# A change to a kernel

A Trainium2 kernel in raw Bass. Each change is traced through the code before it is run; then its result is given, and at the end why.

## The inputs

From the reference program:

~~~python
D_MODEL = 2048
BATCH = 1
SEQ = 256
DEPTH = 1
CHUNK = 64
D_MIX = D_MODEL
D_LRU = D_MIX // 2
N_LRU_HEADS = 8
LRU_HEAD_DIM = D_LRU // N_LRU_HEADS
D_SC = D_MIX - D_LRU
N_SC_GROUPS = 16
SC_GROUP_DIM = D_SC // N_SC_GROUPS
LRU_CONV_W = 4
SC_CONV_W = 3
RG_C = 8.0
D_FF = 5632
EPS = 1e-6
D_IN = 2 * D_LRU + 3 * D_SC
kernel_name = "hybrid_rglru_shortconv_macaron_block"
_drawn_inputs = setup_inputs
def setup_inputs(seed: int = 0) -> dict:
    key = jax.random.key(seed)
    ks = jax.random.split(key, 32)
    f32 = jnp.float32
    def nrm(k, shape, fan_in):
        return jax.random.normal(k, shape, f32) * (fan_in ** -0.5)
    def gain(k, shape):
        return 1.0 + 0.05 * jax.random.normal(k, shape, f32)
    L = DEPTH
    u = jax.random.uniform(ks[20], (L, D_LRU), f32, 0.9, 0.999)
    a0 = u ** (1.0 / RG_C)
    lam = jnp.log(a0) - jnp.log1p(-a0)
    return {
        "x": jax.random.normal(ks[0], (BATCH, SEQ, D_MODEL), f32),
        "ffn1_pre_g": gain(ks[1], (L, D_MODEL)),
        "ffn1_w_gate": nrm(ks[2], (L, D_MODEL, D_FF), D_MODEL),
        "ffn1_w_up": nrm(ks[3], (L, D_MODEL, D_FF), D_MODEL),
        "ffn1_w_down": nrm(ks[4], (L, D_FF, D_MODEL), D_FF),
        "ffn1_post_g": gain(ks[5], (L, D_MODEL)),
        "mix_pre_g": gain(ks[6], (L, D_MODEL)),
        "w_in": nrm(ks[7], (L, D_MODEL, D_IN), D_MODEL),
        "lru_conv_w": nrm(ks[8], (L, LRU_CONV_W, D_LRU), LRU_CONV_W),
        "lru_conv_b": 0.01 * jax.random.normal(ks[9], (L, D_LRU), f32),
        "lru_w_r": nrm(ks[10], (L, N_LRU_HEADS, LRU_HEAD_DIM, LRU_HEAD_DIM), LRU_HEAD_DIM),
        "lru_b_r": 0.01 * jax.random.normal(ks[11], (L, N_LRU_HEADS, LRU_HEAD_DIM), f32),
        "lru_w_i": nrm(ks[12], (L, N_LRU_HEADS, LRU_HEAD_DIM, LRU_HEAD_DIM), LRU_HEAD_DIM),
        "lru_b_i": 0.01 * jax.random.normal(ks[13], (L, N_LRU_HEADS, LRU_HEAD_DIM), f32),
        "lru_lambda": lam,
        "sc_conv_w": nrm(ks[14], (L, SC_CONV_W, D_SC), SC_CONV_W),
        "w_out": nrm(ks[15], (L, D_MIX, D_MODEL), D_MIX),
        "mix_post_g": gain(ks[16], (L, D_MODEL)),
        "ffn2_pre_g": gain(ks[17], (L, D_MODEL)),
        "ffn2_w_gate": nrm(ks[18], (L, D_MODEL, D_FF), D_MODEL),
        "ffn2_w_up": nrm(ks[19], (L, D_MODEL, D_FF), D_MODEL),
        "ffn2_w_down": nrm(ks[21], (L, D_FF, D_MODEL), D_FF),
        "ffn2_post_g": gain(ks[22], (L, D_MODEL)),
    }
def setup_inputs(seed=0):
    import zlib
    import numpy as np
    out = dict(_drawn_inputs(seed))
    spreads = {}
    factors = {'lru_conv_b': 3.309, 'lru_b_r': 64.0, 'lru_b_i': 52.549, 'ffn2_post_g': 3.577}
    for name, (base, spread) in spreads.items():
        noise = np.random.default_rng([zlib.crc32(name.encode()), seed]).standard_normal(out[name].shape)
        drawn = base * np.exp(spread * noise) if base else spread * noise
        out[name] = __import__('jax').numpy.asarray(drawn.astype(out[name].dtype))
    for name, factor in factors.items():
        out[name] = (out[name] * factor).astype(out[name].dtype)
    return out
~~~

## The kernel

This version passes the check below. Parts that the changes do not touch are left out, as marked.

~~~python
import concourse.bass as bass
from concourse import mybir
from contextlib import ExitStack
import math
P = 128
TOK = 2
W = 512
GK = 2
SLOTS = 4
EPS = 1e-6
def hybrid_block_kernel(nc, x, f1_pre, f1_wg, f1_wu, f1_wd, f1_post, mix_pre, w_in, conv_w, conv_b,
                        w_r, b_r, w_i, b_i, lam, sc_w, w_out, mix_post, f2_pre, f2_wg, f2_wu, f2_wd,
                        f2_post, out):
    f32, f32r = mybir.dt.float32, mybir.dt.float32r
    ALU, ACT, AX = mybir.AluOpType, mybir.ActivationFunctionType, mybir.AxisListType
    ds = bass.ds
    D, F = f1_wg.shape[1], f1_wg.shape[2]
# ... lines 18 to 22 left out
    KD, KF = D // P, F // P
    MC = W // P
    NC = D // W
    FC = F // W
    JC = DL // W
    GP, GF = KD // GK, KF // GK
# ... lines 29 to 37 left out
    before, uses, last_use, count = [], [], [None] * SLOTS, [0] * SLOTS
# ... lines 39 to 43 left out
    class Place:
# ... lines 45 to 48 left out
        def count(self, j):
            return self.it * self.stride + (self.g0 + j + 1)
# ... lines 51 to 62 left out
    SEVEN = [(2, 4, 6)] + [(0, 2, 3, 4, 6) if c % 2 else (0, 2, 4, 6) for c in range(1, HALVES)]
# ... lines 64 to 88 left out
    DU = GF - SLOTS
    NU = GF + DU
    KK = list(range(GF)) + [GF - 2, GF - 1]
    for k in range(SLOTS, GF - 2, 2):
        KK += [k + 1, k]
    DS = tuple(g for g, k in enumerate(KK) if k % 2 == 0 and (SLOTS + 2 if g < GF else SLOTS) <= k < GF - 2)
    ND, NF_D = len(DS), (GF - 2 - SLOTS) // 2
    N1, N5, N6, N7, N2, N4, N3, N8 = range(8)
    S1, S2, S4, D1 = range(4)
# ... lines 98 to 108 left out
    with ctx:
        def sb(name, shape, dt=f32):
            return ctx.enter_context(nc.sbuf_tensor(name, shape, dt))
        def sem(name):
            return ctx.enter_context(nc.semaphore(name))
        ring_at = (nc.sbuf_base + 31) // 32 * 32
        raw = sb("raw", [P, SLOTS, GK, W])
        w_hi = sb("w_hi", [P, SLOTS, GK, W], f32r)
        w_lo = sb("w_lo", [P, SLOTS, GK, W], f32r)
        xT_hi = sb("xT_hi", [P, KD, T], f32r)
        xT_lo = sb("xT_lo", [P, KD, T], f32r)
        resid = sb("resid", [P, TOK, D])
        gpost = sb("gpost", [P, D])
        act_g = sb("act_g", [P, TOK, W])
        hid = sb("hid", [P, TOK, W])
        hid_x = sb("hid_x", [P, TOK, W])
        ident = sb("ident", [P, P])
        NB = 2 * KD + (TAPS_A + 4 + TAPS_B) * HEADS
        small_a = sb("small_a", [KD, P])
        small_b = sb("small_b", [NB, P])
        cst = sb("cst", [P, KD + NB])
        sums = sb("sums", [P, 2, TOK, NC + 1])
# ... lines 131 to 136 stand in the diff
        sp8n = sb("sp8n", [P, HEADS])
        line = 512
        first = (nc.sbuf_base + 31) // 32 * 32
        region_at = first + (ring_at - first) % line
        region_size = 4 * 2 * KF * T
        sb("region", [P, (region_at - first + region_size) // 4])
# ... lines 143 to 186 left out
        def d_bank(g, n):
            return bank(n if g >= GF else (n + 4) % 8)
# ... lines 189 to 215 left out
        ps = ctx.enter_context(nc.psum_tensor("ps", [P, 8 * W], f32))
        XP, HD = 4, 6
        def bank(n, width=W, start=0):
            if isinstance(n, int):
                return ps[:, n * W + start:n * W + start + width]
            return ps[:, ds(n * W + start, width)]
        def columns(n, width=W):
            return slice(n * width, n * width + width) if isinstance(n, int) else ds(n * width, width)
        def part(t):
            return slice(t * P, t * P + P)
        raw_full = [sem(f"raw_full{s}") for s in range(SLOTS)]
        hi_ready = sem("hi_ready")
        lo_ready = sem("lo_ready")
        w_used = sem("w_used")
        tok0_done = sem("tok0_done")
        x_in = [sem(f"x_in{k}") for k in range(TOK * NC)]
        table_in = sem("table_in")
        small_a_in, small_b_in = sem("small_a_in"), sem("small_b_in")
        heads_in, gpost_in = sem("heads_in"), sem("gpost_in")
        pool_set = sem("pool_set")
        pads_set = sem("pads_set")
        small_xp = sem("small_xp")
        cst_ready = sem("cst_ready")
        sq_done = sem("sq_done")
# ... lines 240 to 245 stand in the diff
        blk_hi = sem("blk_hi")
        blk_lo = sem("blk_lo")
        blk_sq = sem("blk_sq")
        tot_pre, mean_pre = sem("tot_pre"), sem("mean_pre")
# ... lines 250 to 264 left out
        tanh_done = sem("tanh_done")
        a_done = sem("a_done")
        sqrt_done = sem("sqrt_done")
        y_ready = sem("y_ready")
# ... lines 269 to 274 stand in the diff
        pair_used = sem("pair_used")
        unit_hi, unit_lo = sem("unit_hi"), sem("unit_lo")
        unit_used = sem("unit_used")
        sums_done = sem("sums_done")
# ... lines 279 to 287 left out
        resid_kept, resid_back = sem("resid_kept"), sem("resid_back")
        d_full = [sem(f"d_full{n}") for n in range(4)]
        d_hi_done, d_lo_done, d_used = sem("d_hi_done"), sem("d_lo_done"), sem("d_used")
# ... lines 291 to 299 left out
        rest_added = sem("rest_added")
        kept_out = sem("kept_out")
# ... lines 302 to 318 left out
        def d_count(f, p):
            return NU * f + p + 1
# ... lines 321 to 348 left out
        BLOCKS = [(0, 0), (0, 1), (1, 0), (1, 1), (0, 2), (0, 3), (1, 2), (1, 3)]
        NBLK = len(BLOCKS)
        CONV_W, CONV_B, B_R, B_I, LAM, SC_W = (
            3 * KD + HEADS * n for n in (0, TAPS_A, TAPS_A + 1, TAPS_A + 2, TAPS_A + 3, TAPS_A + 4))
        HI_FIRST = ("split:0 hi:0 split:1 hi:1 split:2 split:3 hi:2 hi:3 split:4 hi:4 split:5 hi:5 "
                    "split:6 split:7 hi:6 hi:7")
# ... lines 355 to 364 stand in the diff
        PHASE = ("up1", "in", "up2")
        Z = [(kind, jc) for kinds in (("gate", "lru"), ("c", "x", "b")) for jc in range(JC) for kind in kinds]
        Z_COL = {kind: n * DL for n, kind in enumerate(("lru", "gate", "b", "c", "x"))}
        NZ = len(Z)
# ... lines 369 to 376 left out
        def _(sync):
# ... lines 378 to 382 left out
            def load_gain(g, first=0, end=D):
                sync.dma_start(gpost[:, first:end], g[:, first:end].broadcast_to([P, end - first])).then_inc(gpost_in, 16)
# ... lines 385 to 398 left out
            def ffn(f):
                up, down = starts[f"up{f + 1}"], starts[f"down{f + 1}"]
                w_gate, w_up, w_down = ffn_w[f]
                for j in range(GP):
                    load_chunk(Place(up), w_gate, 0, [j])
                    for k in (X_LOADS[j] if f == 0 else ()):
                        t, c = BLOCKS[k]
                        sync.dma_start(resid[:, t, columns(c)], x_v[:, t, columns(c)]).then_inc(x_in[k], 16)
                if f == 0:
                    load_small_b()
                for j in range(GP):
                    load_chunk(Place(up + GP), w_up, 0, [j])
                    if f == 1 and j == 3:
                        sync.wait_ge(resid_new, 2 * NBLK)
                        sync.dma_start(keep, resid[:]).then_inc(resid_kept, 16)
# ... lines 414 to 418 left out
                for g in range(NU):
                    if g < 4:
                        sync.wait_ge(unit_used, unit_count(f, (0, HALVES - 1), 4 + g))
                    else:
                        sync.wait_ge(d_used, d_count(f, g - 4))
# ... lines 424 to 433 left out
                    else:
                        sync.dma_start(b.rearrange("p (k n) c -> p k (n c)", k=GK),
                                       w_down[:, k:k + GK, first:first + 2 * W]).then_inc(d_full[g % 4], 16)
                pl = Place(down)
                for j in range(2 * SLOTS):
                    if j < SLOTS:
                        if j % 2 == 0:
                            sync.wait_ge(d_used, d_count(f, NU - 4 + j // 2))
# ... lines 442 to 445 left out
                    if j == SLOTS - 1:
                        for t in range(TOK):
                            sync.dma_start(resid[:, t], keep[:, t] if f else x_v[:, t]).then_inc(resid_back, 16)
                        sync.wait_ge(d_used, d_count(f, DS[-1]))
                        load_gain((f1_post, f2_post)[f], 2 * W)
            def load_half(f, w, q):
                it, c = q
                for p in range(GP):
                    if c == 0 and p < 4:
                        old = Place(starts[f"up{f + 1}"])
                        if p >= 2:
                            sync.wait_ge(lo_ready, old.count(2 * GP - 7 + 2 * p))
                        elif p == 0:
                            sync.wait_ge(blk_sq, NBLK * (2 * f + 1))
# ... lines 460 to 466 left out
                    if seven(q, p):
# ... lines 468 to 472 left out
                        sync.dma_start(raw_u[:, B12], w[:, GK * p + 1, cols(1, 1)]).then_inc(pair_raw[p], 16)
                    if q[1] or p >= 4:
                        sync.wait_ge(unit_used, unit_count(f, q, p - 4))
                    if seven(q, p):
                        sync.dma_start(raw_u[:, B21:B22 + 1].rearrange("p n c -> p (n c)"),
                                       w[:, GK * p, cols(0, 2)]).then_inc(unit_raw[p % 4], 16)
                        sync.dma_start(raw_u[:, B11], w[:, GK * p + 1, cols(0, 1)]).then_inc(unit_raw[p % 4], 16)
                    else:
                        sync.dma_start(raw_u.rearrange("p (k n) c -> p k (n c)", k=GK),
                                       w[:, GK * p:GK * p + GK, cols(0, 2)]).then_inc(unit_raw[p % 4], 16)
# ... lines 483 to 485 left out
            for q, (kind, jc) in enumerate(Z):
                for j in range(GP):
                    if (q, j) in HEADS_LOAD:
                        m, w = HEADS_LOAD[q, j]
                        sync.wait_ge(w_used, starts["in"])
                        sync.dma_start(w_ri[:, m], w[0].rearrange("h d e -> d h e")).then_inc(heads_in, 16)
                    elif (q, j) == (3, 0):
                        sync.wait_ge(fg_done, TOK * NC)
                        load_gain(mix_post)
                    load_chunk(Place(starts["in"] + GP * q), w_in_v, Z_COL[kind] // W + jc, [j])
            load_chunk(Place(starts["out"]), w_out_v, 0, range(GP))
# ... lines 497 to 520 stand in the diff
                    pool.wait_ge(hi_ready, pl.count(j))
                    pool.wait_ge(lo_ready, pl.count(j - 1))
                    s = pl.slot(j)
                    pool.tensor_tensor(w_lo[:, s], raw[:, s], w_hi[:, s].bitcast(f32), ALU.subtract
                                       ).then_inc(lo_ready, 1)
            def pre(r):
                pool.wait_ge(mean_pre, r + 1)
                pool.tensor_tensor(rstd[:, 1, :], mean[:, 1, :], power[:], ALU.pow).then_inc(rstd_pre, 1)
            def forms(f):
                for k, (t, c) in enumerate(BLOCKS):
                    pool.wait_ge(blk_lo, NBLK * 2 * f + k + 1)
                    tiles = slice(MC * c, MC * c + MC)
                    pool.tensor_tensor(x32[:, tiles, part(t)], xT_hi[:, tiles, part(t)].bitcast(f32),
                                       xT_lo[:, tiles, part(t)].bitcast(f32), ALU.add).then_inc(x32_done, 1)
                pool.wait_ge(x32_done, NBLK * (f + 1))
                def form(name, p):
                    return xf32[:, FORM[p, name]:FORM_END:6, 1]
# ... lines 538 to 540 left out
                pool.tensor_tensor(form("D1", 0), tile(0, 1, 0), tile(0, 1, 1), ALU.subtract).then_inc(form_sum, 1)
                pool.tensor_tensor(xf32[:, FORM[0, "D2"], 1], x32[:, 0, part(0)], x32[:, 0, part(1)], ALU.subtract
                                   ).then_inc(form_sum, 1)
                pool.tensor_tensor(form("D1", 1), tile(1, 1, 0), tile(1, 1, 1), ALU.subtract).then_inc(form_sum, 1)
                pre(2 * f)
                pool.tensor_tensor(form("D2", 1), tile(1, 0, 0), tile(1, 0, 1), ALU.subtract).then_inc(form_sum, 1)
                pool.tensor_tensor(form("S1", 0), tile(0, 1, 1), tile(0, 0, 1), ALU.add).then_inc(form_sum, 1)
                pool.wait_ge(form_sum, base + 5)
                pool.tensor_tensor(form("S2", 0), form("S1", 0), tile(0, 1, 0), ALU.subtract).then_inc(form_sum, 1)
                pair_sum(f, 0, 2)
                pool.wait_ge(form_sum, base + 6)
                pool.tensor_tensor(form("S4", 0), tile(0, 0, 0), form("S2", 0), ALU.subtract).then_inc(form_sum, 1)
                def one(name):
                    return xf32[:, FORM[3, name], 1]
                pool.tensor_tensor(one("S1"), x32[:, 7, part(1)], x32[:, 6, part(1)], ALU.add).then_inc(form_sum, 1)
                pool.wait_ge(form_sum, base + 8)
                pool.tensor_tensor(one("S2"), one("S1"), x32[:, 7, part(0)], ALU.subtract).then_inc(form_sum, 1)
                pool.wait_ge(form_sum, base + 9)
                pool.tensor_tensor(one("S4"), x32[:, 6, part(0)], one("S2"), ALU.subtract).then_inc(form_sum, 1)
            def pair_sum(f, q, p):
                first = W + 2 * W * (q // 2)
                pool.wait_ge(pair_raw[p], pair_count(f, (0, q), p))
                pool.dma_start(unit(u_raw, p)[:, B12], ffn_w[f][q % 2][:, GK * p + 1, first:first + W],
                               accum_op=ALU.add).then_inc(unit_sum[p], 16)
# ... lines 565 to 569 left out
            def down_pairs(f):
                for g in DS:
                    if u1_by_dve(f, g):
                        continue
                    n, first = pair_sem(f, g), 2 * W * (g // GF)
                    pool.wait_ge(d_b12[n], d_pairs(f, g))
                    pool.dma_start(d_raw[d_place(g)][:, B12], ffn_w[f][2][:, GK * KK[g] + 1, first:first + W],
                                   accum_op=ALU.add).then_inc(d_pair_sum(f, g)[0], 16)
# ... lines 578 to 594 stand in the diff
            act.dma_start(small_a[:], f1_pre[0].rearrange("(k p) -> k p", p=P)).then_inc(small_a_in, 16)
            act.wait_ge(pool_set, 1)
            sc.activation(act_g[:, 0, 0:1], power[:, 0:1], ACT.Copy).then_inc(table_in, 1)
            act.wait_ge(table_in, 1)
            def split(pl, j):
                s = pl.slot(j)
                act.wait_ge(raw_full[s], pl.loaded(j))
# ... lines 602 to 619 stand in the diff
                for m in range(MC):
                    f = MC * c + m
                    ins = sc.activation(xT_hi[:, f, part(t)], bank(2 * c + t, P, m * P), ACT.Copy,
                                        scale=cst[:, r * KD + f:r * KD + f + 1])
                ins.then_inc(blk_hi, 1)
            def block_squares(r, j):
                for k in (2 * j, 2 * j + 1):
                    t, c = BLOCKS[k]
                    if r:
                        act.wait_ge(resid_new, NBLK * (r - 1) + k + 1)
                    if k or r:
                        act.wait_ge(blk_sq, NBLK * r + k)
                    sc.activation(act_g[:, t], resid[:, t, columns(c)], ACT.Square,
                                  accum_out=sums[:, 1, t, c:c + 1]).then_inc(blk_sq, 1)
# ... lines 634 to 643 left out
            def hidden_copy(f, r, src, first, t):
                act.wait_ge(hid_xp, r)
                tiles = slice(first, first + MC) if isinstance(first, int) else ds(first, MC)
                sc.copy(hT32[:, tiles, part(t)], bank(src).rearrange("p (m q) -> p m q", q=P)).then_inc(hT_out, 1)
# ... lines 648 to 656 left out
            def form_hi_of(f, *ns):
                for n in ns:
                    act.wait_ge(form_sum, NF * f + n + 1)
                    sc.copy(xf[:, FORMS[n], 0], xf32[:, FORMS[n], 1]).then_inc(form_hi, 1)
            FORMS_AT = {GP + 5: (0, 1), GP + 6: (2,), GP + 7: (3,)}
            def first_chunks(f):
                pl = Place(starts[f"up{f + 1}"])
                for j in range(GP, 2 * GP):
                    if j < GP + 4:
                        block_squares(2 * f, j - GP)
                    if f == 0 and j == GP + 6:
                        act.wait_ge(lam_neg, 1)
                        sc.activation(soft[:, 1], soft[:, 0], ACT.Sigmoid).then_inc(lam_sig, 1)
                    split(pl, j)
                    form_hi_of(f, *FORMS_AT.get(j, ()))
                act.wait_ge(w_used, pl.count(GP - 1))
                act.wait_ge(rstd_pre, 1 + 2 * f)
                for t in range(TOK):
                    sc.activation(act_g[:, t], bank(t), ACT.Silu, scale=rstd[:, 1, t:t + 1]).then_inc(silu_done, 1)
# ... lines 676 to 678 left out
            def half_hi(f, q, p):
                act.wait_ge(unit_raw[p % 4], raw_count(f, q, p))
                if q[1] == 0 and p < 2:
                    act.wait_ge(w_used, Place(starts[f"up{f + 1}"]).count(2 * GP - 3 + 2 * p))
                if seven(q, p):
                    act.wait_ge(unit_sum[p], pair_count(f, q, p))
                sc.copy(unit(u_hi, p), unit(u_raw, p)).then_inc(unit_hi, 1)
# ... lines 686 to 747 left out
            def summed_chunks(g0, n_groups, hook):
                with act.Fori(0, NC - 1) as it:
                    pl = Place(g0 + n_groups, it, n_groups)
                    for j in range(n_groups):
                        if j == hook:
                            act.wait_ge(w_used, pl.count(-1))
# ... lines 754 to 756 left out
            def ffn(f):
# ... lines 758 to 794 left out
                for c in range(2):
                    for t in range(TOK):
                        act.wait_ge(rest_added, TOK * NC * f + TOK * c + t + 1)
# ... lines 798 to 800 left out
                for g in DS[ND - NF_D:]:
                    down_sums_hi(f, g)
                    if g < NU - 1:
# ... lines 804 to 806 left out
                for j in range(SLOTS):
                    split(last, j)
                first_sum_out(f, 1)
                for j in range(SLOTS, 2 * SLOTS):
                    split(last, j)
                act.wait_ge(rest_ready, 8 * (f + 1))
                for c in range(2):
                    act.wait_ge(fg_done, TOK * NC * 2 * f + TOK * (c + 1))
# ... lines 815 to 822 stand in the diff
                else:
                    act.wait_ge(d_used, d_count(f, DS[ND - NF_D - 1]))
                sc.copy(rest_of[pair][:, 0, 0], d_bank(GF * pair, N1)).then_inc(n1_out, 1)
            def form_hi_of_down(f, n, late=False):
                act.wait_ge(d_form, 8 * f + 4 * late + n + 1)
                sc.copy(xg[:, D_FORMS[late], n, 0], xg32[:, D_FORMS[late], n, 1]).then_inc(d_form_hi, 1)
            def down_hi(f, p):
# ... lines 830 to 833 left out
                elif p in DS:
                    act.wait_ge(*d_pair_sum(f, p))
                sc.copy(d_hi[n][:], d_raw[n][:]).then_inc(d_hi_done, 1)
            def down_sums_hi(f, p):
                act.wait_ge(d_sums, 2 * ds_count(f, p))
                if p > DS[0]:
                    act.wait_ge(d_used, d_count(f, ds_before(p)))
                sc.copy(dsum_hi[:], dsum[:]).then_inc(dsum_hi_done, 1)
            def z_scale(q):
                act.wait_ge(w_used, starts["in"] + GP * (q + 1))
# ... lines 844 to 850 left out
            def z_take(q):
# ... lines 852 to 855 left out
                for h in range(2):
                    src = bank(XP + h).rearrange("p (m q) -> p m q", q=T)
                    dst = slice(2 * h, 2 * h + 2)
                    if kind == "gate":
                        sc.activation(gl[jc][:, dst], src, ACT.Gelu_apprx_tanh).then_inc(z_taken, 1)
                    elif kind == "lru":
                        sc.copy(xpad[:, dst, pad:], src).then_inc(z_taken, 1)
                    else:
                        sc.copy(cc[:, dst], src).then_inc(z_taken, 1)
            def gates(jc, what, ms):
                for m in ms:
                    hd = jc * MC + m
                    if what == "sigmoid":
# ... lines 869 to 872 left out
                        sc.activation(ii[:, m], bank(HD + m % 2, T, T), ACT.Sigmoid,
                                      bias=cst[:, B_I + hd:B_I + hd + 1]).then_inc(head_sig, 1)
                    elif what == "exp":
                        act.wait_ge(head_sig, hd + 1)
                        sc.activation(aa[:, m], rr[:, m], ACT.Exp, scale=sp8n[:, hd:hd + 1]).then_inc(a_done, 1)
                    else:
                        act.wait_ge(a_done, hd + 1)
                        sc.activation(rr[:, m], rr[:, m], ACT.Tanh, scale=sp4[:, hd:hd + 1]).then_inc(tanh_done, 1)
                if what == "root":
                    act.wait_ge(tanh_done, MC * (jc + 1))
                    sc.activation(bb[:], rr[:], ACT.Sqrt).then_inc(sqrt_done, 1)
# ... lines 884 to 892 left out
            def mixer_steps(q, j):
# ... lines 894 to 899 left out
                for jc, what, ms in GATES.get((q, j), ()):
                    gates(jc, what, ms)
                if (q, j) in Y_PART:
                    n = Y_PART[q, j]
                    act.wait_ge(y_ready, n + 1)
                    sc.copy(hT_hi[:, MC * n:MC * n + MC, :], yy[:]).then_inc(y_hi, 1)
            ffn(0)
            hand_over(1)
            for q in range(1, NZ):
                for j in range(GP):
                    mixer_steps(q, j)
                    split(Place(starts["in"] + GP * q), j)
            for j in range(GP):
                mixer_steps(NZ, j)
                split(Place(starts["out"]), j)
# ... lines 915 to 921 stand in the diff
            steps = [0]
            def chain(ins):
                steps[0] += 1
                ins.then_inc(step, 1)
                dve.wait_ge(step, steps[0])
            def split(pl, j):
                s = pl.slot(j)
                dve.wait_ge(hi_ready, pl.count(j))
                ve.tensor_tensor(w_lo[:, s], raw[:, s], w_hi[:, s].bitcast(f32), ALU.subtract
                                 ).then_inc(lo_ready, 1)
            def gain_bank(d, n, t):
                dve.wait_ge(sq_done, n * TOK + (TOK * NC * d + t + 1))
                dve.wait_ge(gpost_in, 16 * ((1, 3, 4)[d] + (d != 1 and n >= 2)))
# ... lines 935 to 944 stand in the diff
                    dve.wait_ge(resid_back, 32 * (d // 2 + 1))
                    if c < 2:
                        dve.wait_ge(kept_out, 2 * TOK * (d // 2) + TOK * c + t + 1)
                dve.wait_ge(fg_done, TOK * NC * d + TOK * c + t + 1)
                ve.scalar_tensor_tensor(out=resid[:, t, columns(c)], in0=bank(2 * c + t),
                                        scalar=rstd[:, 0, t:t + 1], in1=resid[:, t, columns(c)],
                                        op0=ALU.mult, op1=ALU.add).then_inc(resid_new, 1)
            def block_lo(r, k):
                t, c = BLOCKS[k]
                dve.wait_ge(blk_hi, NBLK * r + k + 1)
                for m in range(MC):
                    f = MC * c + m
                    ins = ve.scalar_tensor_tensor(out=xT_lo[:, f, part(t)], in0=bank(2 * c + t, P, m * P),
                                                  scalar=cst[:, r * KD + f:r * KD + f + 1],
                                                  in1=xT_hi[:, f, part(t)].bitcast(f32),
                                                  op0=ALU.mult, op1=ALU.subtract)
# ... lines 961 to 967 stand in the diff
                        split(pl, n)
                    elif what == "lo":
# ... lines 970 to 977 stand in the diff
                        update(r - 1, n, *BLOCKS[n])
            def pre_norm(r):
                dve.wait_ge(blk_sq, NBLK * (r + 1))
                ve.reduce_sum(tot[:, 1, :], sums[:, 1, :, 0:NC], axis=AX.X).then_inc(tot_pre, 1)
                dve.wait_ge(tot_pre, r + 1)
                ve.tensor_scalar(mean[:, 1, :], tot[:, 1, :], 1 / D, EPS, ALU.mult, ALU.add).then_inc(mean_pre, 1)
            def hidden(f):
                dve.wait_ge(w_used, starts[f"up{f + 1}"] + 2 * GP)
                dve.wait_ge(silu_done, TOK * (f + 1))
                for t in range(TOK):
                    ve.scalar_tensor_tensor(out=hid[:, t], in0=bank(2 + t), scalar=rstd[:, 1, t:t + 1],
                                            in1=act_g[:, t], op0=ALU.mult, op1=ALU.mult).then_inc(hid_done, 1)
            def pair_hidden(f, q, t):
                dve.wait_ge(act_ready, lin(q, 1, TOK * PAIRS * f + t))
                dve.wait_ge(evac, lin(q, EVAC, EVAC * (HALVES * f + 1)))
                ve.scalar_tensor_tensor(out=half(q)[t][:], in0=half(q)[t][:], scalar=rstd[:, 1, t:t + 1],
                                        in1=half((0, 0))[t][:], op0=ALU.mult, op1=ALU.mult).then_inc(pair_hid, 1)
# ... lines 995 to 1113 left out
            def ffn(f):
# ... lines 1115 to 1160 left out
                for c in range(2):
                    for t in range(TOK):
                        add_rest(f, t, c)
                down_lo(f, GF + 1)
                for c in range(2):
                    for t in range(TOK):
                        gain_bank(2 * f, c, t)
                down_lo(f, GF + 2)
                for g in DS[ND - NF_D:]:
                    down_sums(f, g)
                    down_lo(f, g)
                    down_sums_lo(f, g)
                    if g < NU - 1:
                        down_lo(f, g + 1)
                last = Place(down)
# ... lines 1176 to 1181 stand in the diff
                    add_rest(f, t, 2)
                for t in range(TOK):
                    gain_bank(2 * f, 2, t)
            def down_form(f, n, late=False):
                units = D_FORMS[late]
                def tile(k, t):
                    first = GK * (SLOTS + 2 * units.start) + k
                    return hT32[:, first:first + 2 * GK * (units.stop - units.start - 1) + 1:2 * GK, part(t)]
                def form(m):
                    return xg32[:, units, m, 1]
# ... lines 1192 to 1212 left out
            def down_lo(f, p):
                n = d_place(p)
                dve.wait_ge(d_hi_done, d_count(f, p))
# ... lines 1216 to 1218 left out
            def down_sums(f, p):
                b = d_raw[d_place(p)]
                dve.wait_ge(d_full[p % 4], d_loaded(f, p))
                if u1_by_dve(f, p):
                    dve.wait_ge(d_b12[pair_sem(f, p)], d_pairs(f, p))
                    ve.tensor_tensor(b[:, B12], b[:, B12], b[:, B11], ALU.add).then_inc(d_u1, 1)
# ... lines 1225 to 1227 left out
                if p == GF + 3:
                    dve.wait_ge(fg_done, TOK * NC * 2 * f + 2 * TOK)
                elif p > DS[0]:
                    dve.wait_ge(d_used, d_count(f, ds_before(p)))
# ... lines 1232 to 1238 left out
            def down_rest(f, pair):
# ... lines 1240 to 1245 left out
                ve.tensor_tensor(n12, total(N6), n11, ALU.add).then_inc(rest_ready, 1)
# ... lines 1247 to 1252 left out
            def add_rest(f, t, c):
                pl = Place(starts[f"down{f + 1}"])
                dve.wait_ge(rest_ready, 8 * f + 4 * (c // 2 + 1))
                if c < 2:
                    if c + t < 2:
                        dve.wait_ge(pair_done, 3 * f + 2 * c + t + 1)
                    else:
# ... lines 1260 to 1269 stand in the diff
                s, q, neg, w, w2 = (soft[:, n] for n in range(5))
                if what == "lambda":
                    dve.wait_ge(small_xp, 2)
                    ve.tensor_copy(cst[:, KD:], bank(7, NB)).then_inc(cst_ready, 1)
                    dve.wait_ge(cst_ready, 2)
                    lam_t = cst[:, LAM:LAM + HEADS]
                    chain(ve.tensor_scalar(neg, lam_t, -1.0, None, ALU.mult))
                    ve.tensor_tensor(s, lam_t, neg, ALU.min).then_inc(lam_neg, 1)
                elif what == "series":
                    dve.wait_ge(lam_sig, 1)
                    chain(ve.tensor_scalar(w, q, -1.0, 2.0, ALU.mult, ALU.add))
                    chain(ve.reciprocal(w, w))
                    chain(ve.tensor_tensor(w, w, q, ALU.mult))
                    chain(ve.tensor_tensor(w2, w, w, ALU.mult))
# ... lines 1284 to 1314 left out
            def lru(jc, what):
# ... lines 1316 to 1327 left out
                else:
                    if jc:
                        dve.wait_ge(y_lo, jc)
                    ve.tensor_tensor(yy[:], yc[:], gl[jc][:], ALU.mult).then_inc(y_ready, 1)
            def z_take(q):
# ... lines 1333 to 1340 left out
                for h in range(2):
                    src = bank(XP + h).rearrange("p (m q) -> p m q", q=T)
                    dst = slice(2 * h, 2 * h + 2)
                    if kind == "x":
                        ve.tensor_tensor(xpad[:, dst, pad:], src, cc[:, dst], ALU.mult).then_inc(z_taken, 1)
                    else:
                        ve.tensor_tensor(yy[:, dst], src, yc[:, dst], ALU.mult).then_inc(z_taken, 1)
# ... lines 1348 to 1383 left out
            for q in range(1, NZ):
                for j in range(GP):
                    mixer_steps(q, j)
                    split(Place(starts["in"] + GP * q), j)
            for j in range(GP):
                mixer_steps(NZ, j)
                split(Place(starts["out"]), j)
# ... lines 1391 to 1411 stand in the diff
                for t in range(TOK):
                    last = products(pl, j, hi, lo, GK * jk, t, banks[t], jk == 0, jk == n_groups - 1)
                last.then_inc(w_used, 1)
            def last_groups(pl, j0, hi, lo, n_groups, banks, at_group=None, r=None):
                for t in range(TOK):
                    for j in range(j0, n_groups):
                        if r and t == 1 and j == j0 + 2:
                            block_transpose(r, 0)
                        if t == 0:
                            if at_group:
                                at_group(j)
                            pe.wait_ge(lo_ready, pl.count(j))
                        last = products(pl, j, hi, lo, GK * j, t, banks[t], j == 0, j == n_groups - 1)
                        if t == TOK - 1:
                            last.then_inc(w_used, 1)
                    if t == 0:
                        last.then_inc(tok0_done, 1)
            def block_transpose(r, k):
                t, c = BLOCKS[k]
                if r:
                    pe.wait_ge(resid_new, NBLK * (r - 1) + k + 1)
# ... lines 1433 to 1438 left out
            def first_chunk(r):
                pl = Place(starts[PHASE[r]])
                def mm(k, h):
                    t, c = BLOCKS[k]
                    j = 2 * c + h
                    pe.wait_ge(lo_ready, pl.count(j))
                    pe.wait_ge(blk_lo, NBLK * r + k + 1)
                    last = products(pl, j, xT_hi, xT_lo, GK * j, t, bank(t), j == 0, j == GP - 1)
                    if t == TOK - 1:
                        last.then_inc(w_used, 1)
# ... lines 1449 to 1486 left out
            def three(dst, xs, hi, lo, start, stop):
                te.matmul(dst, xs[0], hi, start=start, stop=False)
                te.matmul(dst, xs[0], lo, start=False, stop=False)
                return te.matmul(dst, xs[1], hi, start=False, stop=stop)
            def half_unit(f, q, p):
                c = q[1]
                a12, a22, a11, a21 = ((xT_hi[:, 2 * p + k, part(t)], xT_lo[:, 2 * p + k, part(t)])
                                      for k in range(2) for t in range(2))
                def form(name):
                    n = FORM[p, name]
                    return xf[:, n, 0], xf[:, n, 1]
# ... lines 1498 to 1507 left out
                if not seven(q, p):
                    end = p == GP - 1
# ... lines 1510 to 1521 left out
                first, end = p == SEVEN[c][0], p == SEVEN[c][-1]
# ... lines 1523 to 1571 left out
            def ffn(f):
                up, down = starts[f"up{f + 1}"], starts[f"down{f + 1}"]
                first_chunk(2 * f)
                if f == 0:
                    pe.wait_ge(small_b_in, 16 * 8)
                    te.transpose(bank(7, NB), small_b[:], ident[0:NB, 0:NB]).then_inc(small_xp, 1)
# ... lines 1578 to 1601 left out
            def down_unit(f, g):
                k0, first, last_of_pair = GK * KK[g], g in (0, GF), g == GF - 1
                a12, a22, a11, a21 = ((hT_hi[:, k0 + k, part(t)], hT_lo[:, k0 + k, part(t)])
                                      for k in range(GK) for t in range(TOK))
                b21, b22, b11, b12 = ((d_hi[d_place(g)][:, b], d_lo[d_place(g)][:, b]) for b in (B21, B22, B11, B12))
                def plain(n, x1, b1, x2, b2):
                    three(d_bank(g, n), x1, *b1, first, False)
                    last = three(d_bank(g, n), x2, *b2, False, last_of_pair)
                    if last_of_pair:
                        last.then_inc(pair_done, 1)
                    return last
                pe.wait_ge(d_lo_done, d_count(f, g))
                if g not in DS:
                    plain(N2, a11, b11, a12, b21)
# ... lines 1616 to 1622 stand in the diff
                def form(n):
                    m = (KK[g] - SLOTS) // 2
                    return xg[:, m, n, 0], xg[:, m, n, 1]
                def sum_of(b):
                    return dsum_hi[:, b], dsum_lo[:, b]
                if g == DS[0]:
                    pe.wait_ge(hT_out, ROUNDS * (f + 1))
                    pe.wait_ge(d_form_lo, 8 * f + 4)
                elif g == DS[ND - NF_D - 1]:
                    pe.wait_ge(d_form_lo, 8 * f + 8)
                elif first:
                    pe.wait_ge(fg_done, TOK * NC * 2 * f + 2 * TOK)
                last = three(d_bank(g, N1), a11, *b11, first, end)
# ... lines 1636 to 1642 stand in the diff
                if end:
                    last.then_inc(n6_done, 1)
                last = three(d_bank(g, N7), form(D1), *sum_of(V3), first, end)
                if end:
                    last.then_inc(n7_done, 1)
                three(d_bank(g, N4), a22, *sum_of(V4), False, False).then_inc(d_used, 1)
            def down_last(f, pl, r):
                for j in range(SLOTS):
                    pe.wait_ge(lo_ready, pl.count(j))
                    for t in range(TOK):
# ... lines 1653 to 1665 stand in the diff
                        last.then_inc(tok0_done, 1)
            def z_transpose(q):
                pe.wait_ge(z_out, TOK * (q + 1))
                if q:
                    pe.wait_ge(z_taken, 2 * q)
                for t in range(TOK):
                    for m in range(MC):
                        last = te.transpose(bank(XP + m // 2, P, (m % 2) * T + t * P),
                                            hid[:, t, m * P:m * P + P], ident[:])
# ... lines 1675 to 1690 left out
            te.transpose(bank(6, KD), small_a[:], ident[0:KD, 0:KD]).then_inc(small_xp, 1)
# ... lines 1692 to 1738 left out
~~~

## The check

Each version is built for the chip and then run in the instruction-level simulator with its race detector on. The run must end, and the outputs must be finite and agree with the reference within bounds. A version can fail by a data race, a semaphore race, a deadlock, NaN or inf, wrong values, a read of memory that it has not written, or a refusal by the build. The simulator fills memory that was never written with NaN and refuses most reads of bytes that still belong to an earlier tile.

## Change 1, to the kernel above

~~~diff
--- before.py
+++ after.py
@@ -131,6 +131,7 @@
         tot = sb("tot", [P, 2, TOK])
         mean = sb("mean", [P, 2, TOK])
         rstd = sb("rstd", [P, 2, TOK])
+        root = sb("root", [P, TOK])
         power = sb("power", [P, TOK])
         soft = sb("soft", [P, 5, HEADS])
         sp4 = sb("sp4", [P, HEADS])
@@ -240,6 +241,7 @@
         fg_done = sem("fg_done")
         tot_post = sem("tot_post")
         eps_set = sem("eps_set")
+        root_post = sem("root_post")
         rstd_post = sem("rstd_post")
         resid_new = sem("resid_new")
         blk_xp = sem("blk_xp")
@@ -269,6 +271,7 @@
         y_hi = sem("y_hi")
         y_lo = sem("y_lo")
         stored = sem("stored")
+        last_scaled, last_new = sem("last_scaled"), sem("last_new")
         unit_raw = [sem(f"unit_raw{n}") for n in range(4)]
         pair_raw = {p: sem(f"pair_raw{p}") for p in SEVEN[1]}
         unit_sum = {p: sem(f"unit_sum{p}") for p in SEVEN[1]}
@@ -355,10 +358,9 @@
         LO_FIRST = HI_FIRST.replace("hi", "lo")
         HI = ("square:0 split:0 hi:0 split:1 split:2 square:1 hi:1 split:3 hi:2 hi:3 split:4 hi:4 "
               "split:5 hi:5 split:6 split:7 hi:6 hi:7")
-        LO = ("post:0 update:0 update:1 split:0 lo:0 split:1 post:1 split:2 update:2 lo:1 update:3 "
+        LO = ("part:0 part:1 post:0 update:0 update:1 split:0 lo:0 split:1 post:1 split:2 update:2 lo:1 update:3 "
               "lo:2 update:4 lo:3 bank:0 update:5 split:4 lo:4 bank:1 update:6 lo:5 split:6 "
               "update:7 split:7 lo:6 lo:7")
-        LO_REST = LO.replace("post:0", "rest:0 post:0").replace("split:1", "rest:1 split:1")
         POOL_SPLITS = ((), (3, 5), (3, 5))
         def order(steps):
             return [(what, int(n)) for what, n in (step.split(":") for step in steps.split())]
@@ -497,24 +499,27 @@
             with sync.Fori(0, NC - 1) as it:
                 load_chunk(Place(starts["out"] + GP, it, GP), w_out_v, it + 1, range(GP))
             ffn(1)
-            for n in range(TOK * NC):
-                t, c = n // NC, n % NC
-                sync.wait_ge(resid_new, 2 * NBLK + n + 1)
+            for t, c in [(t, c) for t in range(TOK) for c in (0, 1, NC - 1, 2)]:
+                if c == NC - 1:
+                    sync.wait_ge(last_new, t + 1)
+                else:
+                    sync.wait_ge(resid_new, 2 * NBLK + (NC - 1) * t + c + 1)
                 sync.dma_start(out_v[:, t, columns(c)], resid[:, t, columns(c)]).then_inc(stored, 16)
             sync.wait_ge(stored, 16 * TOK * NC)
         @block.gpsimd
         def _(pool):
             pool.memset(power[:], -0.5).then_inc(pool_set, 1)
-            pool.memset(sums[:, 0, :, NC:], D * EPS).then_inc(eps_set, 1)
+            pool.memset(sums[:, 0, :, NC - 1:NC], D * EPS).then_inc(eps_set, 1)
             pool.memset(ident[:], 0.0).then_inc(pool_set, 1)
             pool.wait_ge(pool_set, 2)
             pool.affine_select(out=ident[:], in_=ident[:], compare_op=ALU.not_equal, fill=1.0, base=0,
                                pattern=[[-1, P]], channel_multiplier=1).then_inc(pool_set, 1)
-            def post(d):
+            def last_updates():
+                pool.wait_ge(resid_back, 64)
                 for t in range(TOK):
-                    pool.wait_ge(tot_post, TOK * d + t + 1)
-                    pool.tensor_tensor(rstd[:, 0, t:t + 1], tot[:, 0, t:t + 1], power[:, 0:1],
-                                       ALU.pow).then_inc(rstd_post, 1)
+                    pool.wait_ge(last_scaled, t + 1)
+                    pool.tensor_tensor(resid[:, t, columns(NC - 1)], hid_x[:, t], resid[:, t, columns(NC - 1)],
+                                       ALU.add).then_inc(last_new, 1)
             def splits(r):
                 pl = Place(starts[PHASE[r]])
                 for j in POOL_SPLITS[r]:
@@ -578,17 +583,15 @@
             forms(0)
             pair_sums(0)
             down_pairs(0)
-            post(0)
             pool.wait_ge(w_used, starts["in"])
             pool.memset(xpad[:, :, 0:pad], 0.0).then_inc(pads_set, 1)
             splits(1)
             pre(1)
-            post(1)
             splits(2)
             forms(1)
             pair_sums(1)
             down_pairs(1)
-            post(2)
+            last_updates()
         @block.scalar
         def _(act):
             sc = nc.scalar
@@ -602,18 +605,32 @@
                 if not pl.first(j):
                     act.wait_ge(w_used, pl.freed(j))
                 sc.copy(w_hi[:, s], raw[:, s]).then_inc(hi_ready, 1)
+            def square_slot(n):
+                if not isinstance(n, int):
+                    return ds(n, 1)
+                return slice(NC, NC + 1) if n == NC - 1 else slice(n, n + 1)
             def bank_square(n, t, out=act_g):
                 sc.activation(out[:, t], bank(n * 2 + t), ACT.Square,
-                              accum_out=sums[:, 0, t, (slice(n, n + 1) if isinstance(n, int) else ds(n, 1))]
+                              accum_out=sums[:, 0, t, square_slot(n)]
                               ).then_inc(sq_done, 1)
             def last_square(d, t):
-                if d != 1:
-                    act.wait_ge(rest_added, TOK * NC * (d // 2) + 3 * TOK + t + 1)
-                elif t == 0:
-                    act.wait_ge(tok0_done, 1 + NC)
+                if t == 0:
+                    act.wait_ge(tok0_done, (1, 1 + NC, 2 + NC)[d])
                 else:
-                    act.wait_ge(w_used, starts["up2"])
+                    act.wait_ge(w_used, starts[("in", "up2", "end")[d]])
+                act.wait_ge(sq_done, TOK * NC * d + TOK * (NC - 2) + t + 1)
                 bank_square(NC - 1, t)
+                act.wait_ge(tot_post, TOK * (d + 1))
+                act.wait_ge(sq_done, TOK * NC * d + TOK * (NC - 1) + t + 1)
+                sc.activation(root[:, t:t + 1], sums[:, 0, t, NC:], ACT.Sqrt, bias=tot[:, 0, t:t + 1]
+                              ).then_inc(root_post, 1)
+            def root_table(d):
+                act.wait_ge(sq_done, TOK * NC * d + 1)
+                sc.activation(root[:, 0:1], sums[:, 0, 0, 0:1], ACT.Sqrt)
+            def last_scale(t):
+                act.wait_ge(fg_done, TOK * NC * 2 + TOK * (NC - 1) + t + 1)
+                act.wait_ge(rstd_post, TOK * 2 + t + 1)
+                sc.activation(hid_x[:, t], hid[:, t], ACT.Copy, scale=rstd[:, 0, t:t + 1]).then_inc(last_scaled, 1)
             def block_hi(r, k):
                 t, c = BLOCKS[k]
                 act.wait_ge(blk_xp, NBLK * r + k + 1)
@@ -815,8 +832,9 @@
                     for t in range(TOK):
                         sc.copy(bank(2 * c + t), kept(c)[:, t]).then_inc(kept_out, 1)
                 for t in range(TOK):
-                    act.wait_ge(rest_added, TOK * NC * f + 2 * TOK + t + 1)
+                    act.wait_ge(rest_added, TOK * NC * f + 3 * TOK + t + 1)
                     bank_square(2, t)
+                root_table(2 * f)
             def first_sum_out(f, pair):
                 if pair:
                     act.wait_ge(n1_done, f + 1)
@@ -915,7 +933,9 @@
             summed_chunks(starts["out"], GP, 3)
             ffn(1)
             last_square(2, 0)
+            last_scale(0)
             last_square(2, 1)
+            last_scale(1)
         @block.vector
         def _(dve):
             ve = nc.vector
@@ -935,10 +955,22 @@
                 out = kept(n)[:, t] if d != 1 and n < 2 else bank(n * 2 + t)
                 ve.scalar_tensor_tensor(out=out, in0=bank(n * 2 + t), scalar=math.sqrt(D if d == 1 else D / 4),
                                         in1=gpost[:, columns(n)], op0=ALU.mult, op1=ALU.mult).then_inc(fg_done, 1)
+            def gain_last(t):
+                if t == 0:
+                    dve.wait_ge(tok0_done, 2 + NC)
+                else:
+                    dve.wait_ge(w_used, starts["end"])
+                dve.wait_ge(kept_out, 4 * TOK)
+                dve.wait_ge(gpost_in, 16 * 5)
+                ve.scalar_tensor_tensor(out=hid[:, t], in0=bank(2 * (NC - 1) + t), scalar=math.sqrt(D / 4),
+                                        in1=gpost[:, columns(NC - 1)], op0=ALU.mult, op1=ALU.mult).then_inc(fg_done, 1)
+            def part_sum(d, t):
+                dve.wait_ge(sq_done, TOK * NC * d + TOK * (NC - 2) + t + 1)
+                dve.wait_ge(eps_set, 1)
+                ve.reduce_sum(tot[:, 0, t:t + 1], sums[:, 0, t, 0:NC], axis=AX.X).then_inc(tot_post, 1)
             def post_norm(d, t):
-                dve.wait_ge(sq_done, TOK * NC * d + TOK * (NC - 1) + t + 1)
-                dve.wait_ge(eps_set, 1)
-                ve.reduce_sum(tot[:, 0, t:t + 1], sums[:, 0, t], axis=AX.X).then_inc(tot_post, 1)
+                dve.wait_ge(root_post, TOK * d + t + 1)
+                ve.reciprocal(rstd[:, 0, t:t + 1], root[:, t:t + 1]).then_inc(rstd_post, 1)
             def update(d, n, t, c):
                 dve.wait_ge(rstd_post, TOK * d + t + 1)
                 if d != 1:
@@ -961,7 +993,7 @@
                 ins.then_inc(blk_lo, 1)
             def hand_over(r):
                 pl = Place(starts[PHASE[r]])
-                for what, n in order((LO_FIRST, LO_REST, LO)[r]):
+                for what, n in order((LO_FIRST, LO, LO)[r]):
                     if what == "split":
                         if n - 1 in POOL_SPLITS[r]:
                             dve.wait_ge(lo_ready, pl.count(n - 1))
@@ -970,8 +1002,8 @@
                         block_lo(r, n)
                     elif what == "post":
                         post_norm(r - 1, n)
-                    elif what == "rest":
-                        add_rest(0, n, NC - 1)
+                    elif what == "part":
+                        part_sum(r - 1, n)
                     elif what == "bank":
                         gain_bank(r - 1, NC - 1, n)
                     else:
@@ -1176,6 +1208,8 @@
                 for j in range(SLOTS):
                     split(last, j)
                 down_rest(f, 1)
+                for t in range(TOK):
+                    add_rest(f, t, NC - 1)
                 for j in range(SLOTS, 2 * SLOTS):
                     split(last, j)
                 for t in range(TOK):
@@ -1260,10 +1294,8 @@
                         dve.wait_ge(d_used, d_count(f, GF - 1))
                 elif c == 2:
                     dve.wait_ge(w_used, pl.count(SLOTS - 1))
-                elif t == 0:
-                    dve.wait_ge(tok0_done, (1 + NC) * f + 1)
                 else:
-                    dve.wait_ge(w_used, pl.count(2 * SLOTS - 1))
+                    dve.wait_ge(d_used, d_count(f, DS[-1]))
                 ve.tensor_tensor(bank(2 * c + t), bank(2 * c + t), rest_of[c // 2][:, t, c % 2], ALU.add
                                  ).then_inc(rest_added, 1)
             def softplus(what):
@@ -1391,21 +1423,23 @@
             summed_chunks(1, starts["out"], GP, 5)
             ffn(1)
             for t in range(TOK):
-                add_rest(1, t, NC - 1)
+                part_sum(2, t)
+            for t in range(TOK):
+                gain_last(t)
                 post_norm(2, t)
-                gain_bank(2, NC - 1, t)
-                for c in range(NC):
-                    update(2, NC * t + c, t, c)
+                for c in range(NC - 1):
+                    update(2, (NC - 1) * t + c, t, c)
         @block.tensor
         def _(pe):
             te = nc.tensor
-            def products(pl, j, hi, lo, kt, t, dst, start, stop):
+            def products(pl, j, hi, lo, kt, t, dst, start, stop, onto=False):
                 s = pl.slot(j)
                 for k in range(GK):
                     xh, xl = hi[:, kt + k, part(t)], lo[:, kt + k, part(t)]
-                    te.matmul(dst, xh, w_hi[:, s, k], start=start and k == 0, stop=False)
-                    te.matmul(dst, xh, w_lo[:, s, k], start=False, stop=False)
-                    last = te.matmul(dst, xl, w_hi[:, s, k], start=False, stop=stop and k == GK - 1)
+                    te.matmul(dst, xh, w_hi[:, s, k], start=start and k == 0, stop=False, skip_group_check=onto)
+                    te.matmul(dst, xh, w_lo[:, s, k], start=False, stop=False, skip_group_check=onto)
+                    last = te.matmul(dst, xl, w_hi[:, s, k], start=False, stop=stop and k == GK - 1,
+                                     skip_group_check=onto)
                 return last
             def group(pl, j, hi, lo, jk, n_groups, banks):
                 pe.wait_ge(lo_ready, pl.count(j))
@@ -1616,7 +1650,7 @@
                     plain(N4, a21, b11, a22, b21)
                     plain(N3, a11, b12, a12, b22)
                     three(d_bank(g, N8), a21, *b12, first, False)
-                    last = three(d_bank(g, N8), a22, *b22, False, last_of_pair)
+                    last = three(d_bank(g, N8), a22, *b22, False, last_of_pair or g == NU - 2)
                     last.then_inc(d_used, 1)
                     return
                 first, end = g in (DS[0], GF + 3), g in (DS[ND - NF_D - 1], DS[-1])
@@ -1636,7 +1670,7 @@
                 if end and g > GF:
                     last.then_inc(n1_done, 1)
                 three(d_bank(g, N2), a12, *b21, False, False)
-                three(d_bank(g, N3), form(S4), *b22, False, False)
+                three(d_bank(g, N3), form(S4), *b22, False, g == NU - 1)
                 three(d_bank(g, N5), form(S1), *b12, first, end)
                 pe.wait_ge(dsum_lo_done, ds_count(f, g))
                 last = three(d_bank(g, N6), form(S2), *sum_of(U2), first, end)
@@ -1653,13 +1687,14 @@
                         last = products(pl, j, hT_hi, hT_lo, GK * j, t, bank((N2, N4)[t]), False, j == SLOTS - 1)
                     last.then_inc(w_used, 1)
                 for t in range(TOK):
+                    pe.wait_ge(rest_added, TOK * NC * f + 2 * TOK + t + 1)
                     for j in range(SLOTS, 2 * SLOTS):
                         if r and t == 1 and j == SLOTS + 3:
                             block_transpose(r, 0)
                         if t == 0:
                             pe.wait_ge(lo_ready, pl.count(j))
                         last = products(pl, j, hT_hi, hT_lo, GK * (j - SLOTS), t, bank((N3, N8)[t]), False,
-                                        j == 2 * SLOTS - 1)
+                                        j == 2 * SLOTS - 1, True)
                         if t == TOK - 1:
                             last.then_inc(w_used, 1)
                     if t == 0:
~~~

### Trace

1. The hunks, in order.
- New SBUF tile `root` [P, TOK]; new semaphores `root_post`, `last_scaled`, `last_new`.
- `LO` gains `part:0 part:1`; `LO_REST` goes.
- Sync stores run in column order 0, 1, 3, 2; column 3 waits on `last_new`.
- Pool: the eps memset moves from slot NC to NC-1 of `sums[:, 0]`; `post` is replaced by `last_updates` (`hid_x`, `resid`).
- ScalarE: `square_slot`; `last_square` gets new waits and a Sqrt into `root`; new `root_table`, `last_scale`; the wait of `bank_square(2, t)` rises to `3 * TOK`.
- VectorE: `gain_last` (writes `hid`), `part_sum`, `post_norm` as a reciprocal; `add_rest(f, t, 3)` moves into `ffn` and waits on `d_used`; new tail.
- TensorE: `onto` flag, two new stops (N8, N3), a `rest_added` wait in `down_last`.

Constants: D = 2048, NC = 4, TOK = 2, NBLK = 8, N3 = 6, N8 = 7.

2. Slots of `sums[:, 0, t]`. Columns 0, 1, 2 go to slots 0, 1, 2, eps sits in slot 3, column 3 goes to slot 4. `part_sum` reduces `0:NC`, and the Sqrt adds slot 4 with `bias=tot`. Could a loop index reach 3 through `ds(n, 1)` and overwrite eps? `act.Fori(0, NC - 1)` gives `it` = 0, 1, 2; the call itself is left out. The root is sqrt(sum + D·EPS), and its reciprocal equals the old power of -0.5. Operands are fp32 in SBUF, and a [P, 1] bias is legal on ScalarE.

3. `rest_added` order. Was: 1-4 for c = 0, 1; 5-6 for c = 2; 7-8 for c = 3. Now 5-6 are c = 3 and 7-8 are c = 2. `bank_square(2, t)` waits for 8f + 6 + t + 1 = 7, 8: matches. `down_last` waits for 8f + 4 + t + 1 = 5, 6: matches c = 3, banks 6 and 7. A cycle? `add_rest(f, t, 3)` needs `rest_ready` 8(f+1) from `down_rest(f, 1)` just before it and `d_used` of `DS[-1]`, both fed by units that precede `down_last`. VectorE's splits 0-3 come before it, so TensorE's first loop is fed. No cycle.

4. Accumulating onto the VectorE write. The Trainium skill, "PSUM — Partial Sum Buffer", states that VectorE writes leave the written-bits alone and a matmul without `first_mm` adds where the bit is set; it warns that a cleared bit overwrites the seed. Banks 6 and 7 were written over all W columns by the N3 and N8 matmuls of the second pair, and the printed code issues no start into them before `down_last`. The bits are set, and the seed is kept. Is N8's last write done? With GF = 22, `DS[-1]` = 39 = NU - 1, the last unit; that page says matmuls complete in program order, so `d_used` at unit 39 covers all earlier ones. Unit 38 is KK = 19, odd, plain, so its stop on N8 is the last N8 write of the units.

5. `last_square` and `root_post`. For d = 0, t = 0: `tok0_done` 1, `sq_done` 5, square (7), `tot_post` 2, `sq_done` 7, Sqrt. For t = 1: `sq_done` 6, square (8), `sq_done` 8. `part:0 part:1` head `LO` and need `sq_done` 5 and 6, issued by ScalarE before the hand-over. For d = 2 the tail runs both `part_sum` first, giving `tot_post` 6. `post_norm` waits for 2d + t + 1: 1, 2 up to 5, 6. The counts agree. The square's dummy output `act_g[:, t]` follows `bank_square(2, t)`, now covered by the `sq_done` wait.

6. Tail counts. `fg_done` after `gain_bank(4, 2, t)` is 22; `gain_last` makes 23, 24; `last_scale` waits for 16 + 6 + t + 1 = 23, 24. `resid_new`: 16 + 3t + c + 1 runs 17-22, equal to the six updates. `gpost_in` 80 equals `16 * (4 + 1)` of `gain_bank` for d = 2. `resid_back` 64 is four loads of 16. All reachable.

7. `root_table(d)`. It writes `root[:, 0:1]` with no increment. The next writer is the Sqrt of `last_square(d, 0)` on the same engine. Its waits: `tot_post` 2(d+1) rests on `sq_done` 6, an instruction before `root_table`; `sq_done` 7 is the completion of `bank_square(3, 0)`, issued after `root_table`. The ScalarE queue is strict FIFO, and the Trainium skill does not say that ScalarE instructions complete in order, so this write-after-write is a possible race. The earlier VectorE read of `root[:, 0:1]` by `post:0` (d = 1) precedes, on that engine, the `add_rest` whose `rest_added` ScalarE waits on, a chain of the same kind.

8. `gain_last(t)` against `last_square(2, t)`. `gain_last(0)` reads `bank(2 * (NC - 1) + 0)` = bank 6 on VectorE. Its waits are `tok0_done >= 6`, `kept_out >= 8`, `gpost_in >= 80`. `last_square(2, 0)` waits for `tok0_done >= 6` and `sq_done >= 21`, then `bank_square(3, 0)` reads `bank(3 * 2 + 0)` = bank 6 on ScalarE, all 128 partitions. What ordered these before? The removed `gain_bank(2, NC - 1, t)` began with `dve.wait_ge(sq_done, n * TOK + (TOK * NC * d + t + 1))` = 23 for t = 0, the completion of that square. That wait went with it. What VectorE has now observed: `part_sum(2, 1)` waits for `sq_done` 22 only, the squares of banks 4 and 5. In the other direction ScalarE waits for `fg_done` 23 only in `last_scale(0)`, after the square. Both engines are released by the same `tok0_done` increment and read bank 6 together.

The Trainium skill, "PSUM — Partial Sum Buffer", states that two engines on one bank and quadrant at once collide, a ScalarE read against a VectorE read included, with an error and wrong data. For t = 1 the pattern repeats on bank 7: both wait on `w_used >= starts["end"]`; `gain_last(1)` follows updates of banks 0, 2, 4, none of which waits for `sq_done` 24. The pair is unordered on every schedule.

9. Remaining places. `hid[:, t]` is written by `gain_last` and read by `last_scale` behind `fg_done`; the `kept_out` 8 wait covers the copies out of `kept`, whose definition is left out. `hid_x[:, t]` goes to Pool behind `last_scaled`; Pool touches SBUF only, and the store waits on `last_new`. `block_transpose(1, 0)` at t = 1 needs `resid_new` 1, reached through `tok0_done` 1, the Sqrt and `post:0`, with splits of the last chunk already issued. The definition of `starts["end"]` and the builder's handling of `skip_group_check` are left out.

10. Weighing. Counts, values and the accumulation onto the seed close in steps 2 to 6. The write to `root` in step 7 is a possible race, met earlier, at the end of the first FFN. The unordered ScalarE and VectorE reads of banks 6 and 7 in step 8 follow from printed lines and are certain. Both are of one kind. The forecast is a data race, a PSUM bank conflict in the kernel's tail, with the residual chance that the detector lets two reads of one bank through.

Verdict before the run: it fails with a data race (chance of passing: 36 in 100).

### Result

The version failed with a data race.

~~~text
PsumBankConflict: PSUM bank conflict (core 0): DVE READ(ps) and the earlier Activation READ(ps) both use PSUM bank 6, partitions 0-31, and nothing orders them: the earlier instruction is Activation instruction #898 and engine DVE is only synchronized with Activation instructions through #896.
Prior Instruction I-4320 : ACT Activation wait:S[sq_done]>=21 out=[dt.float32@act_g_set:[[1024, 128], [1, 512]], dt.float32@sums_set+4:[[20, 128], [1, 1]]] in=[dt.float32@ps_set+3072:[[4096, 128], [1, 512]], 0, 1, 0] func=ActivationFunctionType.Square  update:S[sq_done]++1
Current Instruction I-7417 : DVE TensorScalarPtr wait:S[gpost_in]>=80 out=[dt.float32@hid_set:[[1024, 128], [1, 512]]] in=[dt.float32@ps_set+3072:[[4096, 128], [1, 512]], 22.627416997969522, dt.float32@gpost_set+1536:[[2048, 128], [1, 512]]] op0=AluOpType.mult reverse0=False op1=AluOpType.mult reverse1=False apply_transpose=False is_tensor_scalar_addr=False is_scalar_tensor_tensor=True is_tensor_tensor_scan=False negate_second_output=False  update:S[fg_done]++1
~~~

## Trying a fix

Step 8 found this: DVE's `gain_last(0)`, waiting on `gpost_in` 80, reads bank 6 beside Activation instruction #898, the Square, while synchronized only through #896. A repair must make `gain_last(t)` wait for `sq_done` 23 and 24; bank 7 has the same slip.

~~~diff
--- before.py
+++ after.py
@@ -961,4 +961,5 @@
                 else:
                     dve.wait_ge(w_used, starts["end"])
+                dve.wait_ge(sq_done, TOK * NC * 2 + TOK * (NC - 1) + t + 1)
                 dve.wait_ge(kept_out, 4 * TOK)
                 dve.wait_ge(gpost_in, 16 * 5)
~~~

The waits come to 23 and 24, the completions of the squares of banks 6 and 7, so both reads are ordered. Neither square needs its own `gain_last`: the first needs `tok0_done` and `sq_done` 21, and the second follows `last_scale(0)`, fed by `gain_last(0)` and `post_norm(2, 0)`. No cycle arises. What remains is a second fault later in the tail, around `hid`, `hid_x` or `last_updates`; a pass is likely. Chance of passing: 86 in 100.

The patched version passed the check.

The run confirms that the wait for `sq_done` 23 closes the conflict on bank 6 and that none of the feared later faults in the tail stops the check; the patched version was not run on a chip. The patch cures the fault. It gives up only the overlap of the two reads of a bank, which was the fault itself. Bank 7's wait was not tested apart from bank 6's. The try's "must" is too strong: calling `post_norm(2, t)` before `gain_last(t)` would also order the pair, through `root_post`; that was not tried.

## Why change 1 failed

The deciding rule is on the page that step 8 names, "PSUM — Partial Sum Buffer": two engines on one bank and quadrant at once collide, read against read included. Before the change `post_norm(2, t)` and then `gain_bank` each waited for `sq_done` 23 and 24; the change took both waits out of the tail. A chip would be harmed when the reads overlap: that page measures an error status and wrong read data (not run for this kernel).

The trace in hindsight. Step 8 decided it, and its finding held, but it names only one of the two lost waits: the old `post_norm`, called before `gain_bank`, held the same wait. Step 6 misnames one call: with f = 1, `gain_bank(2 * f, 2, t)` is `gain_bank(2, 2, t)`, not `gain_bank(4, 2, t)`; its count of 22 holds. The result settles step 10's doubt: the detector refuses two unordered reads of one bank. Step 7's possible race on `root[:, 0:1]` was not reported, and the patched version passes with `root_table` unchanged; on the chip it is not run. Steps 2, 4 and 9 rested partly on left-out lines: the loop's `bank_square` call, other starts into banks 6 and 7, `kept`, `starts["end"]`.

To carry over. When a helper that reads a PSUM bank is replaced, or the waits of the calls before it change, list the old waits and check that the reader is still ordered against every other engine's access to that bank in the same quadrants, reads included. Waiting on the producer's semaphore alone releases both readers together.
